# A change to a kernel

A Trainium2 kernel in raw Bass. Each change is traced through the code before it is run; then its result is given, and at the end why.

## The inputs

From the reference program:

~~~python
D_MODEL = 1024
BATCH = 1
SEQ = 256
DEPTH = 1
CHUNK = 64
Q_BLOCK = 128
N_MEM = 256
EPS = 1e-6
HG_HEADS = 4
HG_DK = 128
HG_DV = 128
HG_WIDTH = HG_HEADS * HG_DK
FOX_HEADS = 8
FOX_DH = 64
FOX_WIDTH = FOX_HEADS * FOX_DH
MEM_HEADS = 4
MEM_DH = 128
MEM_WIDTH = MEM_HEADS * MEM_DH
N_BRANCH = 3
D_FF = 2816
CONV_W = 3
IN_SPLITS = (HG_WIDTH, HG_WIDTH, HG_WIDTH, HG_WIDTH,
             FOX_WIDTH, FOX_WIDTH, FOX_WIDTH, FOX_HEADS,
             MEM_WIDTH, N_BRANCH * D_MODEL)
IN_COLS = 4 * HG_WIDTH + 3 * FOX_WIDTH + FOX_HEADS + MEM_WIDTH + N_BRANCH * D_MODEL
HEAD_DIM = 64
N_DIFF_HEADS = (D_MODEL // 2) // (2 * HEAD_DIM)
N_DIL_HEADS = (D_MODEL // 2) // HEAD_DIM
DIFF_WIDTH = N_DIFF_HEADS * 2 * HEAD_DIM
DIL_WIDTH = N_DIL_HEADS * HEAD_DIM
MIX_WIDTH = DIFF_WIDTH + DIL_WIDTH
D_FF_2 = 256 * ((8 * D_MODEL // 3 + 255) // 256)
DILATED_CONFIGS = ((128, 1), (512, 4), (2048, 16))
NUM_BUCKETS = 32
MAX_DISTANCE = 2048
_drawn_inputs = setup_inputs
def setup_inputs(seed=0):
    out = dict(first_inputs(seed))
    for name, value in second_inputs(seed + 1).items():
        if name != "x":
            out[name + "_2"] = value
    return out
def setup_inputs(seed=0):
    import zlib
    import numpy as np
    out = dict(_drawn_inputs(seed))
    spreads = {}
    factors = {'norm_mix_g': 3.459,
     'norm_mem_g': 8.0,
     'hgrn_lb_logits': 8.0,
     'hgrn_norm_g': 6.749,
     'fox_f_bias': 3.678,
     'fox_q_norm_g': 8.0,
     'fox_k_norm_g': 8.0,
     'mem_q_norm_g': 8.0,
     'mem_k_norm_g': 8.0,
     'norm_ffn_g': 11.135,
     'ffn_conv_b': 15.35,
     'ffn1_norm_2': 10.194,
     'lambda_q1_2': 200.0,
     'lambda_k2_2': 200.0,
     'ffn2_norm_2': 30.248,
     'mix_norm_2': 8.0,
     'lambda_k1_2': 64.0,
     'lambda_q2_2': 3.655,
     'subln_gain_2': 64.0,
     'rel_bias_2': 24.784}
    for name, (base, spread) in spreads.items():
        noise = np.random.default_rng([zlib.crc32(name.encode()), seed]).standard_normal(out[name].shape)
        drawn = base * np.exp(spread * noise) if base else spread * noise
        out[name] = __import__('jax').numpy.asarray(drawn.astype(out[name].dtype))
    for name, factor in factors.items():
        out[name] = (out[name] * factor).astype(out[name].dtype)
    return out
~~~

## The kernel

This version passes the check below. Parts that the changes do not touch are left out, as marked.

~~~python
import concourse.bass as bass
from concourse import mybir
from concourse.alu_op_type import AluOpType as ALU
from contextlib import ExitStack
F32 = mybir.dt.float32
F32R = mybir.dt.float32r
U8 = mybir.dt.uint8
I32 = mybir.dt.int32
ACT = mybir.ActivationFunctionType
AXX = mybir.AxisListType.X
EPS = 1e-6
ROOT = 1024 ** -0.5
BIG = 1e30
FF = 2816
HALVES = (1, 2, 4, 8, 16, 32, 64)
LEVELS = [[(b, 32, a, 32 - a) for b in range(0, 128, 32)] for a in HALVES[:5]] + [
    [(b, 32, 32, 32) for b in (0, 64)], [(0, 64, 64, 64)]]
C_ID, C_TRI, C_CM, C_FS = 0, 128, 256, 512
# ... lines 19 to 21 left out
EIGHT = tuple(range(8))
# ... lines 23 to 31 left out
    def take(self):
        self.n += 1
        return self.banks[(self.n - 1) % len(self.banks)]
class Tiles:
    def __init__(self):
        self.at, self.full, self.free = {}, [0] * 8, [0] * 8
    def take(self, key, b, full=True):
        before = self.free[b]
        self.full[b] += full
        self.free[b] += 1
        self.at[key] = (b, self.full[b], self.free[b])
        return before
class Count:
    def __init__(self, sem):
        self.sem, self.n = sem, 0
    def next(self):
        self.n += 1
        return self.sem, 1
    def now(self):
        return self.sem, self.n
# ... lines 52 to 59 left out
def cols(w, a, n=256):
    return w[0][:, a:a + n]
def block(w, r, nr, a, n):
    return w[0][r:r + nr, a:a + n]
def wide_units(k, w):
    return [(("wo", k, c, r), block(w, 512 * r, 512, 512 * c, 512)) for c in (1, 0) for r in (0, 1)]
def row_halves(name, w, a):
    return [((name, r), block(w, 512 * r, 512, a, 512)) for r in range(2)]
def weight_plan(I):
    w_in, w_in2 = I["w_in"], I["w_in_2"]
    plan = [("ff", cols(w_in, 3584, 8))]
    plan += [(("hf", u), cols(w_in, 512 + 256 * u)) for u in range(2)]
# ... lines 72 to 78 stand in the diff
    branches = [[(("br", bi, u), block(I[name], 0, 512, 512 * u, 512)) for u in range(2)]
                for bi, name in enumerate(("w_br_hgrn", "w_br_fox", "w_br_mem"))]
    plan += branches[0][:1]
    plan += [(("mk", u), cols(I["mem_kv_w"], 256 * u)) for u in range(2)]
    plan += row_halves("mv", I["mem_kv_w"], 512)
    plan += branches[0][1:] + branches[1] + branches[2]
    plan += wide_units(1, I["w_out"])
    plan += ffn_plan(0, I["ffn_w_up"], 0, I["ffn_w_up"], FF, I["ffn_w_down"])
    plan += ffn_plan(1, I["ffn1_w_gate_2"], 0, I["ffn1_w_up_2"], 0, I["ffn1_w_down_2"])
    for name, u, a in (("qa", 0, 0), ("ka", 0, 512), ("va", 0, 1024), ("qa", 1, 0), ("ka", 1, 512), ("va", 1, 1024),
                       ("qb", 0, 1536), ("kb", 0, 2048), ("qb", 1, 1536), ("kb", 1, 2048), ("vb", 0, 2560), ("vb", 1, 2560)):
        plan += [((name, u), cols(w_in2, a + 256 * u))]
    plan += wide_units(4, I["w_out_2"])
    plan += ffn_plan(2, I["ffn2_w_gate_2"], 0, I["ffn2_w_up_2"], 0, I["ffn2_w_down_2"])
    return plan
# ... lines 94 to 97 left out
def build(nc, plan, I, out):
    ctx = ExitStack()
    with ctx:
        def sb(name, n, dt=F32, parts=128):
            return ctx.enter_context(nc.sbuf_tensor(name, [parts, n], dt))
        def sem(name):
            return ctx.enter_context(nc.semaphore(name))
# ... lines 105 to 113 left out
        BIGT = sb("BIGT", 6144)
# ... lines 115 to 117 left out
        P = [sb(f"P{i}", 512) for i in range(2)]
# ... lines 119 to 124 left out
        ps = ctx.enter_context(nc.psum_tensor("ps", [128, 4096], F32))
        bank = [ps[:, 512 * i:512 * i + 512] for i in range(8)]
# ... lines 127 to 131 left out
        raw_in = [sem(f"raw_in{i}") for i in range(NR)]
        first_in = [sem(f"first_in{p}") for p in range(5)]
        w1_in = [sem(f"w1_in{p}") for p in range(2)]
        x_in, c_in, gt_in, vt_in, fb_in, lam_in, masks_in, mem_in, mt_in, gain_in, bias_in, out_st = (
            sem(n) for n in ("x_in", "c_in", "gt_in", "vt_in", "fb_in", "lam_in", "masks_in", "mem_in", "mt_in", "gain_in",
                             "bias_in", "out_st"))
        xt_hi, xt_lo, mt_hi, mt_lo = (sem(n) for n in ("xt_hi", "xt_lo", "mt_hi", "mt_lo"))
        w0_hi, w0_lo, w1_hi, w1_lo = (sem(n) for n in ("w0_hi", "w0_lo", "w1_hi", "w1_lo"))
        ps_full = [sem(f"ps_full{b}") for b in range(8)]
        ps_free = [sem(f"ps_free{b}") for b in range(8)]
        w_hi, w_lo, turn_hi, down_done, half_done = (sem(n) for n in ("w_hi", "w_lo", "turn_hi", "down_done", "half_done"))
        turn_lo_half = sem("turn_lo_half")
        rstd_made, diag_made, ones_set = (sem(n) for n in ("rstd_made", "diag_made", "ones_set"))
        sq_made = sem("sq_made")
        a_seq, v_seq, p_seq = sem("a_seq"), sem("v_seq"), sem("p_seq")
        f_sig, q_sig, q_made, g_sig, g_made = (sem(n) for n in ("f_sig", "q_sig", "q_made", "g_sig", "g_made"))
        am_clear, near_placed = sem("am_clear"), sem("near_placed")
        lb_sub, lb_exp, steps_set = sem("lb_sub"), sem("lb_exp"), sem("steps_set")
        lam_mul, lam_sum, lam_exp, lam_made = (sem(n) for n in ("lam_mul", "lam_sum", "lam_exp", "lam_made"))
        f_made, k_made, f_ln = (sem(n) for n in ("f_made", "k_made", "f_ln"))
        dec_sub, dec_exp, dec_mul = (sem(n) for n in ("dec_sub", "dec_exp", "dec_mul"))
        ch_sub, ch_exp, ch_mul = (sem(n) for n in ("ch_sub", "ch_exp", "ch_mul"))
        ho_sq, ho_sum, ho_rs, ya_made = (sem(n) for n in ("ho_sq", "ho_sum", "ho_rs", "ya_made"))
        lg_neg, lg_abs, lg_exp, lg_one, lg_ln, lf_made = (
            sem(n) for n in ("lg_neg", "lg_abs", "lg_exp", "lg_one", "lg_ln", "lf_made"))
        fk_made, fq_made = (sem(n) for n in ("fk_made", "fq_made"))
        lf_clear = sem("lf_clear")
        mem_sq, mem_rs, gate_sig = (sem(n) for n in ("mem_sq", "mem_rs", "gate_sig"))
        h_sq, h_sum, h_made = (sem(n) for n in ("h_sq", "h_sum", "h_made"))
# ... lines 161 to 167 stand in the diff
        fin_pre, fin_root = sem("fin_pre"), sem("fin_root")
        ident = C[:, C_ID:C_ID + 128]
        tri = C[:, C_TRI:C_TRI + 128]
        cm = C[:, C_CM:C_CM + 256]
# ... lines 172 to 177 left out
        QA, KA = BIGT[:, 4096:5120], BIGT[:, 5120:6144]
        QB, KB = Q, K
        ROW = (slice(0, 64), slice(64, 128))
        first = BIGT[:, 0:4096].rearrange("p (k s n) -> p k s n", s=2, n=256)
        merged, times = BIGT[:, 0:2048], K[:, 0:256]
# ... lines 183 to 204 left out
        def bias_map(i):
            kind, h = MAPS2[i][0], MAPS2[i][1]
            n = 2 * h + MAPS2[i][2] if kind == "diff" else 8 + h
            return BIGT[:, n * 256:n * 256 + 256]
        U = {key: i for i, (key, _) in enumerate(plan)}
        NU = len(plan)
        tiles = Tiles()
        at = tiles.at
        unit_end = {}
        turn_no, first_half = {}, {}
        half_count = [0]
        def full(key):
            return ps_full[at[key][0]], at[key][1]
        def free(key):
# ... lines 219 to 224 stand in the diff
            return plan[i][1]
        def hT_at(k):
            return hTh[:, k * 256:k * 256 + 256], hTl[:, k * 256:k * 256 + 256]
        def x_first(k):
# ... lines 229 to 270 left out
        def pe_program(pe):
            W, T = Banks(0, 1), Banks(2, 3, 4, 5)
            WF, UP = Banks(0, 1, 6, 7), Banks(0, 6)
            def take(key, b, filled=True):
                before = tiles.take(key, b, filled)
                if before:
                    pe.wait_ge(ps_free[b], before)
                return bank[b]
            def weights(i):
                pe.wait_ge(w_lo, i + 1)
            def three(o, lw, rw, ks, first, last, ready=None):
                (lh, ll), (rh, rl) = lw, rw
                for k in ks:
                    for j, (l, r) in enumerate(((lh, rh), (lh, rl), (ll, rh))):
                        if j == 0 and ready is not None and ready(k) is not None:
                            pe.wait_ge(*ready(k))
                        ins = pe.matmul(o, l(k), r(k), start=first and k == ks[0] and j == 0,
                                        stop=last and k == ks[-1] and j == 2)
                return ins
            def wide(o, lh, ks, first, ready=None):
                for k in ks:
                    if ready is not None:
                        pe.wait_ge(*ready(k))
# ... lines 294 to 298 left out
            def weight_left(i, n, o):
                s = i % NS
                return (lambda k: wh[s][:, k * n + o:k * n + o + 128], lambda k: wl[s][:, k * n + o:k * n + o + 128])
# ... lines 302 to 304 left out
            def weight_wide(i, r):
                s = i % NS
                return (lambda k: wh[s][:, (k - 4 * r) * 512:(k - 4 * r) * 512 + 512],
                        lambda k: wl[s][:, (k - 4 * r) * 512:(k - 4 * r) * 512 + 512])
            def left(src, m):
                return (lambda k: src(k)[0][:, m * 128:m * 128 + 128], lambda k: src(k)[1][:, m * 128:m * 128 + 128])
            def right(src):
                return (lambda k: src(k)[0], lambda k: src(k)[1])
            def rows_out(key, banks, mid=None):
                i, b = U[key], banks.take()
                t = take(key, b)
                weights(i)
                for m in range(2):
                    ins = three(t[:, m * 256:m * 256 + 256], weight_left(i, 256, m * 128), right(hT_at),
                                EIGHT, True, True)
                    if m == 0 and mid:
                        mid()
                ins.then_inc(ps_full[b], 1)
                unit_end[i] = full(key)
# ... lines 324 to 326 left out
            def up_each(*keys):
                for key in keys:
                    b, ts = take_two(key)
# ... lines 330 to 335 left out
                    ins.then_inc(ps_full[b], 1)
                    unit_end[U[key]] = full(key)
            def up_both(*keys):
                bs, ts = [0, 0], [None, None]
# ... lines 340 to 361 left out
            def toks_halves(name, banks, mids):
                bs = [banks.take(), banks.take()]
                for r in range(2):
                    i = U[name, r]
                    weights(i)
                    for m in range(2):
                        t = bank[bs[m]] if r else take((name, m), bs[m])
                        ins = three(t[:, :], left(hT_at, m), weight_wide(i, r), EIGHT[4 * r:4 * r + 4], r == 0, r == 1)
                        if r:
                            ins.then_inc(ps_full[bs[m]], 1)
                        elif m == 1:
                            ins.then_inc(half_done, 1)
                            half_count[0] += 1
                            unit_end[i] = (half_done, half_count[0])
                        if (r, m) in mids:
                            mids[r, m]()
                unit_end[i] = full((name, 1))
# ... lines 379 to 425 left out
            def up_pair(keys, k):
                bs, ts = [0, 0], [None, None]
# ... lines 428 to 431 left out
                def lows(j, ks, last):
# ... lines 433 to 435 left out
                    if last:
                        ins.then_inc(ps_full[bs[j]], 1)
# ... lines 438 to 458 left out
            ts = [take(("hf", 0, m), bs[m]) for m in range(2)]
            weights(i_ff)
            for n, ks in enumerate(PIECES):
# ... lines 462 to 464 left out
                if n == 4:
                    ins.then_inc(ps_full[b_ff], 1)
                pe.wait_ge(*((w0_lo, n + 1) if n < 4 else (w_lo, i + 1)))
                for m in range(2):
                    ins = three(ts[m][:, 0:256], weight_left(i, 256, m * 128), right(hT_at), ks, n == 0, n == 4)
                    if n == 4:
                        ins.then_inc(ps_full[bs[m]], 1)
# ... lines 472 to 479 left out
            ins.then_inc(ps_full[b], 1)
# ... lines 481 to 484 left out
            def forget_turn():
# ... lines 486 to 490 left out
                ins.then_inc(ps_full[b], 1)
            toks_halves("hi", WF, {(0, 0): forget_turn})
            def own_products():
# ... lines 494 to 501 left out
                ins.then_inc(ps_full[b], 1)
            def level_products(n):
# ... lines 504 to 511 left out
                ins.then_inc(ps_full[b], 1)
            def cross_products():
# ... lines 514 to 519 left out
                ins.then_inc(ps_full[b], 1)
            def hgrn_out():
                for m in range(2):
# ... lines 523 to 529 left out
                    for h in range(4):
                        o = t[:, h * 128:h * 128 + 128]
                        iv = [Iv[:, j * 512 + h * 128:j * 512 + h * 128 + 128] for j in range(2)]
                        if m == 1:
# ... lines 534 to 547 stand in the diff
            pe.matmul(t[:, 0:128], diag[:, 0:128], tri, start=True, stop=True)
            pe.matmul(t[:, 128:256], diag[:, 0:128], ones[:, :], start=True, stop=False)
            pe.matmul(t[:, 128:256], diag[:, 128:256], tri, start=False, stop=True).then_inc(ps_full[b], 1)
            def score_operands(a, i, m, n):
# ... lines 552 to 556 left out
            def scores(a, i):
# ... lines 558 to 573 left out
                ins.then_inc(ps_full[b], 1)
            def pair_scores(i):
                bs = [T.take(), T.take()]
                ts = [take(("s", 1, i + j), bs[j]) for j in range(2)]
# ... lines 578 to 583 left out
                for m in range(2):
                    x, z = cuts(1, i)[m]
                    for j in range(2):
                        ins = pe.matmul(ts[j][:, x:z], q[ROW[j], c + m * 128:c + m * 128 + 128], k[ROW[j], c:c + z - x],
                                        start=True, stop=True)
                        if m == 1:
                            ins.then_inc(ps_full[bs[j]], 1)
            def turns(a, i):
                b = T.take()
                t = take(("t", a, i), b)
                if a and i < 8:
                    pe.wait_ge(comb_made, i + 1)
                    src = combined(i // 2)
                else:
                    pe.wait_ge(share_made, shares_at(a, i))
                    src = P[i % 2]
# ... lines 600 to 602 left out
                ins.then_inc(ps_full[b], 1)
# ... lines 604 to 654 left out
                    elif v % 2 == 0:
                        pair_values(a, v)
                if t is not None:
                    turns(a, t)
# ... lines 659 to 675 stand in the diff
                toks_out(key, W)
            pe.wait_ge(ya_made, 2)
            for p in range(2):
                turn(("rd", p), Sg, p, 512)
            toks_out(("fq", 1), W)
            head_turn("fq", 0, E0)
            head_turn("fk", 0, E1)
            toks_out(("fk", 1), W, mid=lambda: step(0, 0))
            step(0, 1)
            toks_out(("fv", 1), W, mid=lambda: step(0, 2, 0))
# ... lines 686 to 702 left out
            toks_out(("mk", 1), W)
            toks_halves("mv", W, {(0, 0): lambda: head_turn("mk", 0, E1), (0, 1): lambda: step(0, 8),
# ... lines 705 to 707 left out
            branch(0, 1, 0, yT_at)
            step(0, 10, 9)
            branch(0, 1, 1, yT_at)
            step(0, 11, None, [8])
            branch(1, 0, 0, hT_at, lambda k: free(("fo", k // 2)) if k % 2 == 0 else None)
            step(0, None, 10, [9])
            branch(1, 0, 1, hT_at)
            step(0, None, 11, [10])
# ... lines 716 to 724 stand in the diff
            def stretch(key, t, m, ks):
                ins = three(t[:, :], left(yhT_at, m), weight_wide(U[key], key[3]), ks, ks[0] == 0, ks[-1] == 7)
                if ks[-1] == 7:
                    ins.then_inc(ps_full[at["out", key[1], key[2], m][0]], 1)
                if m == 1 and ks[-1] == 7:
                    unit_end[U[key]] = full(("out", key[1], key[2], 1))
                elif m == 1 and ks[-1] == 3:
                    ins.then_inc(half_done, 1)
                    half_count[0] += 1
                    unit_end[U[key]] = (half_done, half_count[0])
            def second_half(k):
                ts = begin_half(k, 0)
                weights(U["wo", k, 0, 0])
                for m in range(2):
                    stretch(("wo", k, 0, 0), ts[m], m, EIGHT[:4])
                norm_turn(k, 2)
                norm_turn(k, 3)
                weights(U["wo", k, 0, 1])
                for m in range(2):
# ... lines 744 to 755 stand in the diff
            acc = (4, 5, 2, 3)
            def down_part(f, j, n, t=None, c=0, w=512):
                i, m, nh, o = U["down", f, j], n % 2, n // 2, j % 2 * 512
                fresh = t is not None or j == 0
                if t is None:
                    t = take(("acc", f, n), acc[n]) if j == 0 else bank[acc[n]]
                return three(t[:, 0:w], (lambda k: yTh[:, o + k * 256 + m * 128:o + k * 256 + m * 128 + 128],
# ... lines 763 to 768 left out
            def ffn(f, k, k_next):
# ... lines 770 to 792 left out
                for n in (2, 3, 0, 1):
                    down_part(f, 10, n).then_inc(ps_full[acc[n]], 1)
# ... lines 795 to 799 left out
            def last_units(f):
# ... lines 801 to 809 left out
                down_part(f, 10, 2).then_inc(ps_full[acc[2]], 1)
                down_part(f, 10, 0).then_inc(ps_full[acc[0]], 1)
                down_part(f, 9, 3)
                down_part(f, 10, 3).then_inc(ps_full[acc[3]], 1)
                down_part(f, 9, 1).then_inc(ps_full[acc[1]], 1)
                unit_end[U["down", f, 9]] = full(("acc", f, 1))
                b0 = UP.take()
                for h in range(2):
                    b = b0 + h
                    t = take(("last", h), b)
                    down_part(f, 10, 1, t, 256 * h, 256).then_inc(ps_full[b], 1)
# ... lines 821 to 846 left out
            ts = begin_half(4, 1, W)
# ... lines 848 to 862 left out
        def act_program(act):
            seq = Count(a_seq)
            hi_next = [0]
            def hi_to(i):
                while hi_next[0] <= min(i, NU - 1):
                    j = hi_next[0]
                    hi_next[0] += 1
                    n = width(j)
                    if j >= NS:
                        act.wait_ge(*unit_end[j - NS])
                    act.wait_ge(*raw_ready(j))
                    act.activation(wh[j % NS][:, 0:n], raw[j % NR][:, 0:n], ACT.Copy).then_inc(w_hi, 1)
            def begin(key, ahead=2):
                hi_to(U[key] + ahead)
# ... lines 877 to 880 left out
            def values_hi(key, done, hi, p):
                act.wait_ge(pv_done, done)
                act.activation(hi[:, p * 512:p * 512 + 512], bank[at[key][0]][:, :], ACT.Copy).then_inc(turn_hi, 1)
# ... lines 884 to 889 left out
            def squares(k, half, ready=()):
                for m in range(2):
                    if ready:
                        act.wait_ge(*ready[m])
# ... lines 894 to 896 left out
                    act.activation(E0[:, m * 512:m * 512 + 512], X[:, m * 1024 + half * 512:m * 1024 + half * 512 + 512],
                                   ACT.Square, scale=ROOT, accum_out=stat[k][0][:, 2 * half + m:2 * half + m + 1]).then_inc(sq_made, 1)
            def toks_scaled(dst, key, rs, n=256):
                act.wait_ge(*full(key))
                t = bank[at[key][0]]
                act.activation(dst[:, 0, :], t[:, 0:n], ACT.Copy, scale=rs[:, 0:1]).then_inc(*seq.next())
                act.activation(dst[:, 1, :], t[:, n:2 * n], ACT.Copy, scale=rs[:, 1:2]).then_inc(*emptied(key))
            def half_scaled(dst, name, m, rs):
                act.wait_ge(*full((name, m)))
                act.activation(dst[:, m * 512:m * 512 + 512], bank[at[name, m][0]][:, :], ACT.Copy,
                               scale=rs[:, m:m + 1]).then_inc(*emptied((name, m)))
            def gained_hi(ks, g, src, made):
                for k in ks:
                    act.activation(hTh[:, k * 256:k * 256 + 256], src(k), ACT.Copy, scale=gain_col(g, k)).then_inc(made, 1)
            def norm_turns(k, hold):
# ... lines 912 to 914 left out
                act.wait_ge(*unit_end[hold])
                for p in (0, 1):
                    turn_hi_gained(("n", k, p), p, k)
            rs0, mrs = stat[0][1], mstat[1]
            act.dma_start(GT[:, :], I["gains"]).then_inc(gt_in, 16)
            act.wait_ge(ones_set, 1)
            act.activation(lams, ones[:, 0:2], ACT.Copy).then_inc(*seq.next())
            act.wait_ge(gt_in, 16)
            for n, ks in enumerate(PIECES):
                act.wait_ge(first_in[n], 16)
                gained_hi(ks, 0, x_first, xt_hi)
                if n == 0:
                    act.activation(wh[0][:, 0:64], GT[:, 48:112], ACT.Copy).then_inc(w_hi, 1)
                act.activation(first_wide(wh[1], ks), first[:, ks[0]:ks[-1] + 1, 1, :],
                               ACT.Copy).then_inc(*((w0_hi, 1) if n < 4 else (w_hi, 1)))
            for p in range(2):
                c = slice(p * 1024, p * 1024 + 1024)
                act.wait_ge(w1_in[p], 16)
                act.activation(wh[2][:, c], raw[2][:, c], ACT.Copy).then_inc(*((w_hi, 1) if p else (w1_hi, 1)))
# ... lines 934 to 950 left out
            for m in range(2):
                half_scaled(Sg, "hg", m, rs0)
# ... lines 953 to 959 left out
            toks_scaled(v3(ffx), "fft", rs0, 8)
# ... lines 961 to 963 left out
            act.activation(ffa, ffa, ACT.Ln).then_inc(lg_ln, 1)
            act.wait_ge(f_made, 1)
            act.activation(E1, E0, ACT.Ln).then_inc(f_ln, 1)
# ... lines 967 to 979 stand in the diff
                for m in range(2):
                    if half or m:
# ... lines 982 to 995 stand in the diff
                                       ACT.Copy).then_inc(near_placed, 1)
                    for j in range(4):
                        gate_sigmoid(j)
                elif u == 8:
# ... lines 1000 to 1005 stand in the diff
                elif u == 10:
# ... lines 1007 to 1012 stand in the diff
                n = HEADS.index((name, u))
                d = v3(dst)[:, :, u * 256:u * 256 + 256]
                toks_scaled(d, (name, u), src)
# ... lines 1016 to 1020 left out
            def exps(a, i):
# ... lines 1022 to 1029 left out
                for m in range(2):
                    x, z = cuts(a, i)[m]
                    c = slice(2 * i + m, 2 * i + m + 1)
                    act.activation(P[i % 2][:, x:z], t[:, x:z], ACT.Exp, bias=mn[:, c], scale=-1.0,
                                   accum_out=den[:, c]).then_inc(*(emptied(key) if m else seq.next()))
# ... lines 1035 to 1067 left out
            act.wait_ge(*unit_end[U["mq", 1]])
# ... lines 1069 to 1083 left out
            for m in range(2):
                half_scaled(Vm, "mv", m, mrs)
            begin(("br", 0, 1))
            act.wait_ge(*unit_end[U["mv", 1]])
# ... lines 1088 to 1090 left out
            exps(0, 11)
            begin(("br", 1, 0))
            begin(("br", 1, 1))
            for p in range(2):
# ... lines 1095 to 1108 stand in the diff
                begin(("wo", k, 0, 0))
                act.wait_ge(*x_ready(k, 3))
                squares(k, 1)
                act.wait_ge(*unit_end[U["wo", k, 1, 0] - 1])
                for p in (2, 3):
                    turn_hi_gained(("n", k, p), p, k)
                begin(("wo", k, 0, 1))
            def norm_pair(key, k):
                hi_to(U[key] + 1)
# ... lines 1118 to 1124 stand in the diff
            def second_sums(key):
                n, (_, t) = up_no(key), sums(key)
                act.wait_ge(*full(key))
                if n >= 2:
                    act.wait_ge(*free(up_key(n - 2) + ("x",)))
                act.activation(v3(crossed_out(n)), t, ACT.Copy).then_inc(cross_made, 1)
            def ffn(f, k, yT_free, k_next):
                for j in range(11):
# ... lines 1133 to 1135 left out
                    if j == 0:
                        hi_to(U[keys[0]] + 1)
                        norm_turns(k, U["wo", k, 0, 1] if k == 1 or k == 4 else U["up", k - 2, 10, 1])
# ... lines 1139 to 1149 left out
                    if f == 0:
# ... lines 1151 to 1157 left out
                        if 2 <= j < 6:
                            act.wait_ge(bias_in, 32)
                            piece = BIGT[:, j * 1024 - 2048:j * 1024 - 1024]
                            act.activation(piece, piece, ACT.Copy, scale=-1.0).then_inc(bias_neg, 1)
# ... lines 1162 to 1170 left out
                    if j >= 2:
                        act.wait_ge(*unit_end[U["down", f, j - 2]])
                    elif j == 0:
                        act.wait_ge(*unit_end[yT_free])
                    act.activation(yTh[:, j % 2 * 512:j % 2 * 512 + 512], g[:, :], ACT.Copy).then_inc(y_hi, 1)
                if k_next is not None:
# ... lines 1177 to 1179 left out
                    act.wait_ge(*unit_end[U["down", f, 9] - 1])
# ... lines 1181 to 1219 left out
            act.wait_ge(*unit_end[U["down", 1, 10]])
# ... lines 1221 to 1226 left out
            act.wait_ge(*unit_end[U["vb", 1]])
# ... lines 1228 to 1262 left out
        def dve_program(dve):
            seq = Count(v_seq)
            lo_next = [0]
            def lo_to(i):
                while lo_next[0] <= min(i, NU - 1):
                    j = lo_next[0]
                    lo_next[0] += 1
                    n = width(j)
                    dve.wait_ge(w_hi, j + 1)
                    dve.tensor_tensor(wl[j % NS][:, 0:n], raw[j % NR][:, 0:n], wh[j % NS][:, 0:n].bitcast(F32),
                                      ALU.subtract).then_inc(w_lo, 1)
            def lo_half(j, part):
                c = slice(part * 1024, part * 1024 + 1024)
                if part == 0:
                    dve.wait_ge(w_hi, j + 1)
                else:
                    lo_next[0] = j + 1
                dve.tensor_tensor(wl[j % NS][:, c], raw[j % NR][:, c], wh[j % NS][:, c].bitcast(F32),
                                  ALU.subtract).then_inc(*((w_lo, 1) if part else seq.next()))
            def begin(key, ahead=2):
                lo_to(U[key] + ahead)
# ... lines 1284 to 1347 left out
            def rows_scaled(dst, key, scale=None):
                o, i = v3(dst), v3(bank[at[key][0]][:, :])
                dve.wait_ge(*full(key))
                if scale is None:
                    ins = dve.tensor_tensor(o, i, by_token(2), ALU.mult)
                else:
                    ins = dve.scalar_tensor_tensor(out=o, in0=i, scalar=scale, in1=by_token(2), op0=ALU.mult, op1=ALU.mult)
                ins.then_inc(*emptied(key))
            def gained_lo(ks, g, src, hi_made, made):
                for k in ks:
                    c = slice(k * 256, k * 256 + 256)
                    dve.wait_ge(hi_made, k + 1)
                    dve.scalar_tensor_tensor(out=hTl[:, c], in0=src(k), scalar=gain_col(g, k), in1=hTh[:, c].bitcast(F32),
                                             op0=ALU.mult, op1=ALU.subtract).then_inc(made, 1)
            for n, ks in enumerate(PIECES):
                gained_lo(ks, 0, x_first, xt_hi, xt_lo)
                if n == 0:
                    dve.wait_ge(w_hi, 1)
                    dve.tensor_tensor(wl[0][:, 0:64], GT[:, 48:112], wh[0][:, 0:64].bitcast(F32), ALU.subtract).then_inc(w_lo, 1)
                dve.wait_ge(*((w0_hi, n + 1) if n < 4 else (w_hi, 2)))
                dve.tensor_tensor(first_wide(wl[1], ks), first[:, ks[0]:ks[-1] + 1, 1, :], first_wide(wh[1], ks).bitcast(F32),
                                  ALU.subtract).then_inc(*((w0_lo, 1) if n < 4 else (w_lo, 1)))
            for p in range(2):
                c = slice(p * 1024, p * 1024 + 1024)
                dve.wait_ge(*((w_hi, 3) if p else (w1_hi, 1)))
                dve.tensor_tensor(wl[2][:, c], raw[2][:, c], wh[2][:, c].bitcast(F32),
                                  ALU.subtract).then_inc(*((w_lo, 1) if p else (w1_lo, 1)))
            lo_next[0] = 3
            dve.wait_ge(*full("ff"))
            dve.tensor_copy(F2[0:8, 0:256], bank[at["ff"][0]][0:8, 0:256]).then_inc(*emptied("ff"))
# ... lines 1378 to 1400 left out
            dve.tensor_tensor(lbe[:, 0:4], L0, lbm, ALU.subtract).then_inc(lb_sub, 1)
            dve.tensor_tensor(lbe[:, 4:8], L1, lbm, ALU.subtract).then_inc(lb_sub, 1)
# ... lines 1403 to 1425 left out
            def level_sub(n):
                half = HALVES[n]
# ... lines 1428 to 1431 left out
                dve.tensor_tensor(v[:, :, 0, :], end, g[:, :, 0, :], ALU.subtract).then_inc(dec_sub, 1)
                if half < 64:
                    dve.tensor_tensor(v[:, :, 1, :], g[:, :, 1, :], end, ALU.subtract).then_inc(dec_sub, 1)
# ... lines 1435 to 1441 left out
            def near_out(key, n, a):
                mk = masks[:, n * 32 + a:n * 32 + 32].unsqueeze(1).to_broadcast([128, 8, 32 - a])
                dve.wait_ge(*full(key))
                dve.copy_predicated(heads(Near, 8)[:, :, a:32], mk,
                                    heads(bank[at[key][0]][:, 0:256], 8)[:, :, a:32]).then_inc(*emptied(key))
            def level_out(n):
# ... lines 1448 to 1453 left out
                for x, w, a, z in LEVELS[n]:
                    dve.tensor_copy(heads(Am[x:x + w, :], 8)[:, :, x + a:x + a + z],
                                    heads(bank[at[key][0]][x:x + w, 0:8 * w], 8)).then_inc(
                                        *(emptied(key) if x == LEVELS[n][-1][0] else seq.next()))
            dve.wait_ge(f_ln, 1)
            dve.wait_ge(steps_set, 2)
            dve.tensor_tensor_scan(G, Vt[:, :], E1, 0.0, ALU.mult, ALU.add).then_inc(*seq.next())
# ... lines 1461 to 1467 stand in the diff
            def chunk_sub():
                g4, e4 = (x.rearrange("p (h c b) -> p h c b", h=4, b=64) for x in (G, E1))
                last = [g4[:, :, c, 63:64] for c in range(4)]
                dve.tensor_tensor(c01.unsqueeze(2), last[0], last[1], ALU.add).then_inc(*seq.next())
                dve.wait_ge(*seq.now())
                dve.wait_ge(*full(("lv", 5)))
                dve.tensor_tensor(e4[:, :, 0, :], c01.unsqueeze(2).to_broadcast([128, 4, 64]), g4[:, :, 0, :],
                                  ALU.subtract).then_inc(ch_sub, 1)
                dve.tensor_tensor(e4[:, :, 1, :], last[1].to_broadcast([128, 4, 64]), g4[:, :, 1, :],
                                  ALU.subtract).then_inc(ch_sub, 1)
# ... lines 1478 to 1490 left out
            def hgrn_scaled():
                dve.wait_ge(ho_rs, 1)
                dve.wait_ge(g_made, 2)
                for m in range(2):
                    s = Sg[:, m * 512:m * 512 + 512]
                    dve.tensor_tensor(heads(P[m][:, :], 4), heads(bank[6 + m][:, :], 4),
                                      hoy[:, 4 * m:4 * m + 4].unsqueeze(2).to_broadcast([128, 4, 128]),
                                      ALU.mult).then_inc(*emptied(("ho", m)))
# ... lines 1499 to 1508 stand in the diff
                    level_out(u - 1)
                    level_mul(u)
                elif u == 7:
# ... lines 1512 to 1523 stand in the diff
            dve.wait_ge(*free("fcum"))
            def head_sum(name, u, sq, ss, n):
                dve.wait_ge(h_sq, HEADS.index((name, u)) + 1)
                dve.tensor_reduce(ss[:, head_cols(name, u)], sq.rearrange("p (a d) -> p a d", d=n), AXX,
                                  ALU.add).then_inc(h_sum, 1)
            def head_out(name, u, dst, gain_col, scale):
                key = ("ht", name, u)
                dve.wait_ge(*full(key))
                dve.tensor_scalar(dst[:, u * 512:u * 512 + 512], bank[at[key][0]][:, :], gain_col, scale, ALU.mult,
                                  ALU.mult).then_inc(*emptied(key))
            def fox_out(name, u, dst, scale):
                key = ("ht", name, u)
                dve.wait_ge(*full(key))
                for j in range(2):
                    r = ROW[j]
                    dve.tensor_scalar(dst[j][r, u * 512:u * 512 + 512], bank[at[key][0]][r, :], col(name)[r], scale,
                                      ALU.mult, ALU.mult).then_inc(*(emptied(key) if j else seq.next()))
# ... lines 1541 to 1553 left out
            def combine(h):
# ... lines 1555 to 1561 left out
                for m in range(2):
                    x, z = cuts(1, i)[m]
                    dve.scalar_tensor_tensor(out=combined(h)[:, x:z], in0=P[1][:, x:z], scalar=c[:, m:m + 1], in1=P[0][:, x:z],
                                             op0=ALU.mult, op1=ALU.subtract).then_inc(comb_made, 1)
# ... lines 1566 to 1585 left out
            def copies(a, i):
# ... lines 1587 to 1594 left out
                dve.tensor_copy(turned(a, i)[:, 0:n], bank[at[key][0]][:, 0:n]).then_inc(*emptied(key))
            def gated(bi, u, half):
                p = 2 * u + half
                key = ("br", bi, u, half)
                g = BIGT[:, bi * 2048 + p * 512:bi * 2048 + p * 512 + 512]
                d = merged[:, p * 512:p * 512 + 512]
                dve.wait_ge(*full(key))
                dve.tensor_tensor(g, bank[at[key][0]][:, :], g, ALU.mult).then_inc(*emptied(key))
                if bi == 2:
                    dve.wait_ge(*free(key))
                    dve.wait_ge(mrg_fox, p + 1)
                    dve.tensor_tensor(d, d, g, ALU.add).then_inc(mrg_all, 1)
# ... lines 1607 to 1682 left out
            gated(0, 1, 1)
            guards(0, 11)
            shares(0, 10)
            gated(1, 0, 0)
            copies(0, 10)
            shares(0, 11)
            begin(("br", 1, 0))
            gated(1, 0, 1)
            copies(0, 11)
            gated(1, 1, 0)
            begin(("br", 1, 1))
            for p in range(2):
                turn_lo_part(("mo", p), hTh[:, 1024:2048], hTl[:, 1024:2048], p)
            gated(1, 1, 1)
# ... lines 1697 to 1714 stand in the diff
                        xs, key = X[:, m * 1024 + c * 512:m * 1024 + c * 512 + 512], ("out", k, c, m)
                        dve.wait_ge(*full(key))
                        dve.tensor_tensor(xs, xs, bank[at[key][0]][:, :], ALU.add).then_inc(*emptied(key))
                for r in range(2):
                    begin(("wo", k, 1, r))
                x_half(1)
                begin(("wo", k, 0, 0))
                for p in (2, 3):
                    turn_lo_gained(("n", k, p), p, k)
                begin(("wo", k, 0, 1))
                x_half(0)
            def x_part(f, n, scale):
# ... lines 1727 to 1729 left out
                dve.scalar_tensor_tensor(out=xs, in0=bank[at["acc", f, n][0]][:, :], scalar=scale, in1=xs, op0=ALU.mult,
                                         op1=ALU.add).then_inc(*emptied(("acc", f, n)))
            def ffn(f, k, scale, k_next):
                for j in range(11):
# ... lines 1734 to 1775 left out
                    if f == 0 and 6 <= j < 8:
                        dve.wait_ge(bias_neg, 4)
                        piece = heads(BIGT[:, j * 1024 - 4096:j * 1024 - 3072], 4)
                        dve.tensor_tensor(piece, piece, times.unsqueeze(1).to_broadcast([128, 4, 256]),
                                          ALU.subtract).then_inc(bias_made, 1)
                    o = j % 2 * 512
                    dve.wait_ge(y_hi, n + 1)
                    dve.tensor_tensor(yTl[:, o:o + 512], g[:, :], yTh[:, o:o + 512].bitcast(F32),
                                      ALU.subtract).then_inc(y_lo, 1)
# ... lines 1785 to 2066 left out
def laid_out(inputs):
    import numpy as np
    I = {name: np.asarray(a) for name, a in inputs.items()}
    c, masks, row, times, log_times = constants()
    weights = weight_plan(I)
    plan = [(key, w.shape[0] // 128 * w.shape[1]) for key, w in weights]
# ... lines 2073 to 2098 left out
def kernel(**inputs):
# ... lines 2100 to 2103 left out
    plan, laid = laid_out(inputs)
# ... lines 2105 to 2112 left out
~~~

## The check

Each version is built for the chip and then run in the instruction-level simulator with its race detector on. The run must end, and the outputs must be finite and agree with the reference within bounds. A version can fail by a data race, a semaphore race, a deadlock, NaN or inf, wrong values, a read of memory that it has not written, or a refusal by the build. The simulator fills memory that was never written with NaN and refuses most reads of bytes that still belong to an earlier tile.

## Change 1, to the kernel above

~~~diff
--- before.py
+++ after.py
@@ -72,7 +72,8 @@
     plan += [(("hq", u), cols(w_in, 256 * u)) for u in range(2)]
     plan += row_halves("hg", w_in, 1536)
     plan += row_halves("hi", w_in, 1024)
-    plan += [(("gate", u), cols(w_in, 4104 + 256 * u)) for u in range(12)]
+    for c in range(6):
+        plan += row_halves(("gate", c), w_in, 4104 + 512 * c)
     for u in range(2):
         plan += [((name, u), cols(w_in, a + 256 * u)) for name, a in (("fq", 2048), ("fk", 2560), ("fv", 3072))]
     plan += [(("mq", u), cols(w_in, 3592 + 256 * u)) for u in range(2)]
@@ -161,7 +162,7 @@
         guard, pv_done, comb_made, share_made = sem("guard"), sem("pv_done"), sem("comb_made"), sem("share_made")
         bias_neg, bias_made = sem("bias_neg"), sem("bias_made")
         oa_sq, oa_sum, oa_done, sub_made = (sem(n) for n in ("oa_sq", "oa_sum", "oa_done", "sub_made"))
-        mrg_fox, mrg_all, m_hi, m_lo = (sem(n) for n in ("mrg_fox", "mrg_all", "m_hi", "m_lo"))
+        mrg_fox, mrg_all, m_hi = (sem(n) for n in ("mrg_fox", "mrg_all", "m_hi"))
         cross_made, up_made, act_made = (sem(n) for n in ("cross_made", "up_made", "act_made"))
         cv_in, cv_out, ff_act, ff_y, y_hi, y_lo = (sem(n) for n in ("cv_in", "cv_out", "ff_act", "ff_y", "y_hi", "y_lo"))
         fin_sq, fin_hn, fin_rs, fin_a, fin_v = (sem(n) for n in ("fin_sq", "fin_hn", "fin_rs", "fin_a", "fin_v"))
@@ -219,6 +220,8 @@
             return ps_free[at[key][0]], at[key][2]
         def emptied(key):
             return ps_free[at[key][0]], 1
+        def gate_unit(u):
+            return U[("gate", u // 2), u % 2]
         def raw_ready(i):
             return raw_in[i % NR], 16 * (i // NR)
         def width(i):
@@ -534,14 +537,18 @@
                             pe.matmul(o, Ax[:, h * 128:h * 128 + 128], iv[0], start=True, stop=False)
                         ins = pe.matmul(o, Am[:, (2 * h + m) * 128:(2 * h + m) * 128 + 128], iv[m], start=m == 0, stop=True)
                     ins.then_inc(ps_full[6 + m], 1)
-            for u in range(12):
-                rows_out(("gate", u), WF if u < 8 else W, mid=cross_products if u == 10 else None)
+            def levels_after(u):
                 if u == 0:
                     own_products()
                 elif u < 8:
                     level_products(u - 1)
                 elif u == 10:
                     hgrn_out()
+            for c in range(6):
+                mids = {(0, 1): lambda: levels_after(2 * c), (1, 1): lambda: levels_after(2 * c + 1)}
+                if c == 5:
+                    mids[0, 0] = cross_products
+                toks_halves(("gate", c), WF if c < 4 else W, mids)
             b = T.take()
             t = take("fcum", b)
             pe.wait_ge(lf_made, 4)
@@ -659,17 +666,20 @@
             def head_turn(name, u, src):
                 pe.wait_ge(h_made, HEADS.index((name, u)) + 1)
                 turn(("ht", name, u), src, u, 512, False)
-            def branch(bi, u, half, src, ready=None):
+            def branch(bi, u, m, src, ready=None):
                 i, b = U["br", bi, u], W.take()
-                t = take(("br", bi, u, half), b)
-                if half == 0:
+                t = take(("br", bi, u, m), b)
+                if m == 0:
                     weights(i)
-                for m in range(2):
-                    o = (2 * half + m) * 128
-                    ins = three(t[:, m * 256:m * 256 + 256], weight_left(i, 512, o), right(src), EIGHT[:4], True, True,
-                                ready if m == 0 else None)
-                ins.then_inc(ps_full[b], 1)
-                unit_end[i] = full(("br", bi, u, half))
+                three(t[:, :], left(src, m), weight_wide(i, 0), EIGHT[:4], True, True, ready).then_inc(ps_full[b], 1)
+                unit_end[i] = full(("br", bi, u, m))
+            def merged_turn(p):
+                t = take(("mg", p), 6 + p % 2)
+                pe.wait_ge(mrg_all, p // 2 * 2 + 2)
+                for q in range(4):
+                    x = p // 2 * 1024 + q % 2 * 512 + (p % 2 * 2 + q // 2) * 128
+                    ins = pe.transpose(t[:, q * 128:q * 128 + 128], merged[:, x:x + 128], ident)
+                ins.then_inc(ps_full[6 + p % 2], 1)
             def hT_c(k):
                 return hT_at(k + 4)
             for key in (("fq", 0), ("fk", 0), ("fv", 0)):
@@ -716,9 +726,12 @@
             branch(1, 1, 0, hT_at)
             step(0, None, None, [11])
             branch(1, 1, 1, hT_at)
-            for u in range(2):
-                for half in range(2):
-                    branch(2, u, half, hT_c, (lambda k: free(("mo", k // 2)) if k % 2 == 0 else None) if (u, half) == (0, 0) else None)
+            branch(2, 0, 0, hT_c, lambda k: free(("mo", k // 2)) if k % 2 == 0 else None)
+            branch(2, 0, 1, hT_c)
+            branch(2, 1, 0, hT_c)
+            merged_turn(0)
+            merged_turn(1)
+            branch(2, 1, 1, hT_c)
             def begin_half(k, c, banks=T):
                 bs = [banks.take(), banks.take()]
                 return [take(("out", k, c, m), bs[m]) for m in range(2)]
@@ -744,12 +757,15 @@
                     stretch(("wo", k, 0, 1), ts[m], m, EIGHT[4:])
             ts = begin_half(1, 1)
             weights(U["wo", 1, 1, 0])
-            pe.wait_ge(m_lo, 2)
-            for m in range(2):
-                stretch(("wo", 1, 1, 0), ts[m], m, EIGHT[:4])
+            pe.wait_ge(*free(("mg", 0)))
+            pe.wait_ge(*free(("mg", 1)))
+            stretch(("wo", 1, 1, 0), ts[0], 0, EIGHT[:4])
+            merged_turn(2)
+            merged_turn(3)
+            stretch(("wo", 1, 1, 0), ts[1], 1, EIGHT[:4])
             weights(U["wo", 1, 1, 1])
             for n, ks in enumerate(((4, 5), (6, 7))):
-                pe.wait_ge(m_lo, 3 + n)
+                pe.wait_ge(*free(("mg", 2 + n)))
                 for m in range(2):
                     stretch(("wo", 1, 1, 1), ts[m], m, ks)
             second_half(1)
@@ -967,13 +983,14 @@
             begin(("hi", 1))
             for m in range(2):
                 half_scaled(Iv, "hi", m, rs0)
-            begin(("gate", 0))
+            hi_to(gate_unit(0) + 2)
             def level(n):
                 act.wait_ge(dec_sub, 2 * n + 2)
                 act.activation(E[n % 2], E[n % 2], ACT.Exp).then_inc(dec_exp, 1)
             def gate_sigmoid(j):
                 g = BIGT[:, j * 1024:j * 1024 + 1024]
-                act.wait_ge(*free(("gate", 2 * j + 1)))
+                for m in range(2):
+                    act.wait_ge(*free((("gate", j), m)))
                 act.activation(g, g, ACT.Sigmoid).then_inc(gate_sig, 1)
             def mem_squares(half):
                 act.wait_ge(mem_in, 16)
@@ -982,14 +999,21 @@
                         act.wait_ge(mem_sq, 2 * half + m)
                     act.activation(Vm[:, 0:512], Hn[:, m * 1024 + half * 512:m * 1024 + half * 512 + 512], ACT.Square,
                                    accum_out=mstat[0][:, 2 * half + m:2 * half + m + 1]).then_inc(mem_sq, 1)
+            def gate_out(u):
+                c, m = u // 2, u % 2
+                half_scaled(BIGT[:, c * 1024:c * 1024 + 1024], ("gate", c), m, rs0)
             level(0)
             for u in range(12):
-                begin(("gate", u))
+                hi_to(gate_unit(u) + 2)
+                if u >= 2 and u % 2 == 0 and u < 8:
+                    gate_out(u - 1)
                 if u in (5, 6):
                     mem_squares(u - 5)
                 if 1 <= u <= 6:
                     level(u)
                 elif u == 7:
+                    gate_out(6)
+                    gate_out(7)
                     act.wait_ge(*free(("lv", 4)))
                     for x in range(0, 128, 32):
                         act.activation(heads(Am[x:x + 32, :], 8)[:, :, x:x + 32], heads(Near[x:x + 32, :], 8),
@@ -1000,6 +1024,8 @@
                     act.wait_ge(ch_sub, 4)
                     act.activation(E1, E1, ACT.Exp).then_inc(ch_exp, 1)
                 elif u == 9:
+                    gate_out(8)
+                    gate_out(9)
                     act.wait_ge(*full("ax"))
                     act.wait_ge(lam_made, 1)
                     act.activation(Ax[:, :], bank[at["ax"][0]][:, :], ACT.Copy).then_inc(*emptied("ax"))
@@ -1007,6 +1033,9 @@
                     for m in range(2):
                         act.wait_ge(*full(("ho", m)))
                         act.activation(P[m][:, :], bank[6 + m][:, :], ACT.Square).then_inc(ho_sq, 1)
+                if u in (1, 3, 5, 11):
+                    gate_out(u - 1)
+            gate_out(11)
             for j in (4, 5):
                 gate_sigmoid(j)
             def head_norm(name, u, src, dst, sq):
@@ -1095,14 +1124,16 @@
                 values_hi(("mo", p), values_at(0, 9 + 2 * p), hTh[:, 1024:2048], p)
             def merged_hi(p):
                 h = (hTh if p > 1 else yTh)[:, p % 2 * 512:p % 2 * 512 + 512]
-                act.wait_ge(mrg_all, p + 1)
+                act.wait_ge(*full(("mg", p)))
                 act.wait_ge(*unit_end[U["br", 1, 1] if p > 1 else U["br", 0, 1]])
-                act.activation(h, merged[:, p * 512:p * 512 + 512], ACT.Copy).then_inc(m_hi, 1)
+                act.activation(h, bank[6 + p % 2][:, :], ACT.Copy).then_inc(m_hi, 1)
             begin(("br", 2, 0))
+            begin(("br", 2, 1))
             merged_hi(0)
-            begin(("br", 2, 1))
-            for p in (1, 2, 3):
-                merged_hi(p)
+            merged_hi(1)
+            begin(("wo", 1, 1, 0))
+            merged_hi(2)
+            merged_hi(3)
             def project(k):
                 for r in range(2):
                     begin(("wo", k, 1, r))
@@ -1118,7 +1149,7 @@
                 norm_turns(k, U["wo", k, 0, 1] if k in (1, 4) else U["up", k - 2, 10, 1])
                 hi_to(U[key] + 3)
             def toeplitz():
-                act.wait_ge(m_lo, 4)
+                act.wait_ge(*free(("mg", 3)))
                 act.dma_start(BIGT[:, 0:4096], I["bias"]).then_inc(bias_in, 16)
                 act.wait_ge(pv_done, 12)
                 act.dma_start(times, I["times"]).then_inc(bias_in, 16)
@@ -1461,7 +1492,7 @@
             lo_to(U["hi", 1] + 2)
             dve.wait_ge(*seq.now())
             level_sub(0)
-            lo_to(U["gate", 0] + 2)
+            lo_to(gate_unit(0) + 2)
             level_mul(0)
             dve.wait_ge(masks_in, 16)
             dve.wait_ge(am_clear, 2)
@@ -1499,10 +1530,9 @@
                     dve.wait_ge(*free(("ho", m)))
                     dve.tensor_tensor(s, s, P[m][:, :], ALU.mult).then_inc(ya_made, 1)
             for u in range(12):
-                lo_to(U["gate", u] + (1 if u else 2))
+                lo_to(gate_unit(u) + (1 if u else 2))
                 if 1 <= u < 7:
                     level_sub(u)
-                rows_scaled(BIGT[:, u * 512:u * 512 + 512], ("gate", u))
                 if u == 0:
                     near_out("kq", 0, 0)
                 elif u < 7:
@@ -1512,12 +1542,12 @@
                     level_out(6)
                 elif u == 8:
                     chunk_sub()
-                    lo_to(U["gate", u] + 2)
+                    lo_to(gate_unit(u) + 2)
                     chunk_mul()
                 elif u == 10:
                     hgrn_sums()
                 if u:
-                    lo_to(U["gate", u] + 2)
+                    lo_to(gate_unit(u) + 2)
             hgrn_scaled()
             dve.wait_ge(*full("fcum"))
             dve.tensor_copy(F2[:, :], bank[at["fcum"][0]][:, 0:256]).then_inc(*emptied("fcum"))
@@ -1697,18 +1727,18 @@
             def merged_lo(p):
                 h, l = (x[:, p % 2 * 512:p % 2 * 512 + 512] for x in ((hTh, hTl) if p > 1 else (yTh, yTl)))
                 dve.wait_ge(m_hi, p + 1)
-                dve.tensor_tensor(l, merged[:, p * 512:p * 512 + 512], h.bitcast(F32), ALU.subtract).then_inc(m_lo, 1)
+                dve.tensor_tensor(l, bank[6 + p % 2][:, :], h.bitcast(F32), ALU.subtract).then_inc(*emptied(("mg", p)))
             begin(("br", 2, 0))
             gated(2, 0, 0)
+            begin(("br", 2, 1))
             gated(2, 0, 1)
+            gated(2, 1, 0)
             merged_lo(0)
-            gated(2, 1, 0)
             merged_lo(1)
+            gated(2, 1, 1)
+            begin(("wo", 1, 1, 0))
             merged_lo(2)
-            gated(2, 1, 1)
-            lo_half(U["br", 2, 1] + 2, 0)
             merged_lo(3)
-            lo_half(U["br", 2, 1] + 2, 1)
             def project(k):
                 def x_half(c):
                     for m in range(2):
~~~

### Trace

1. The diff, hunk by hunk.
 - Plan: 12 `("gate", u)` units become 12 `(("gate", c), r)` units.
 - Semaphores: `m_lo` goes.
 - `gate_unit` maps u to the new key.
 - PE gates: `rows_out` becomes `toks_halves`, with level work in `mids`.
 - PE `branch`: tokens become the stationary side. `merged_turn` is new, in banks 6 and 7.
 - PE branch 2: `merged_turn(0)` and `(1)` are interleaved.
 - PE first `wo` unit: waits on `free(("mg", p))` replace those on `m_lo`; turns 2 and 3 are interleaved.
 - ACT: `gate_out` evacuates gates; `gate_sigmoid` waits on two tiles; `merged_hi` reads PSUM; `toeplitz` waits on `free(("mg", 3))`.
 - DVE: `rows_scaled` for gates goes; `merged_lo` reads PSUM; begins are reordered.

2. Unit shapes and keys. An old unit is 1024 rows by 256, or 8·256 = 2048 per partition. A new one is 512 rows by 512, or 4·512 = 2048. There are 12 either way, so later indices hold. `row_halves` makes keys `(name, r)` with name `("gate", c)`, and `U[name, r]` in `toks_halves` and `U[("gate", u // 2), u % 2]` both match. u=0 gives (gate 0, 0); u=7 gives (gate 3, 1); u=11 gives (gate 5, 1).

3. Do the lambdas capture a late `c`? `mids[r, m]()` is called inside `toks_halves` in the same trip, so c=0 gives `levels_after(0)`, then `(1)`. At c=5, `cross_products` runs at (0,0), `hgrn_out` at (0,1). The order own, lv 0 to 6, cross, out is kept.

4. Gate values. `left(hT_at, m)` puts tokens on partitions with 512 columns free. `half_scaled` applies `rs[:, m:m + 1]`, one factor per token, and writes `BIGT[c*1024 + m*512 ...]`. `gated(bi, u, half)` reads `bi * 2048 + (2u+half) * 512`. With c = 2·bi+u and half = m these are equal: bi=2, u=1, m=1 gives 5632 both ways. The branch product uses `left(src, m)` and `weight_wide(i, 0)`, giving token block m by columns 512u, in matching layout. Its 512 fp32 fill exactly one bank.

5. Is every gate evacuated once, before its sigmoid? ACT trips: u=1 out 0; u=2 out 1; u=3 out 2; u=4 out 3; u=5 out 4; u=6 out 5; u=7 out 6 and 7; u=9 out 8 and 9; u=11 out 10, then 11. All twelve occur. `gate_sigmoid(0..3)` follows out 7 at u=7, and waits `free` of both m tiles, which covers both writes of its 1024 columns. The same-engine read after write therefore has a semaphore.

6. Can PE and ACT lock over gate banks? c=0 and c=1 consume the four WF banks. c=2 needs outs 0 and 1, at ACT u=1 and 2. ACT `level(1)` before out 0 needs `dec_sub` 4 from DVE u=1, and DVE u=0 needs only early products such as `own_products` at c=0 (0,1). c=3 needs outs 2 and 3 at u=3 and 4; `level(3)` and its DVE subtraction depend on earlier products, which PE issued before c=3. c=4 on banks 0 and 1 needs at worst outs 6 and 7 at ACT u=7, placed before that trip's `lv` 4 wait; PE finishes c=3's accumulation before `level_products(6)`. c=5 needs outs 8 and 9: ACT u=9 does both ahead of `full("ax")`, which PE produces after c=5's first take. That ordering is essential and is present. ACT u=8 needs `ch_sub` 4, based on lv 5 and 6, already issued.

7. Weight slots through c. NS is left out; three slots is the tightest case for `ahead=2`. Then `hi_to(gate_unit(u)+2)` waits for unit u−1's end. For r=0 that is `half_done`, incremented before the (0,1) mid; for r=1 it is `full`, before the (1,1) mid. At u=11 it needs c=5's `half_done`, which precedes `hgrn_out`. It resolves.

8. DVE lost `rows_scaled`, with its wait on PE. Could `level_sub(u)` or `level_mul(u)` now overrun operands PE still reads? In trip u−1 DVE ran `level_out(u-2)`, which consumes lv u−2, before `level_sub(u)` rewrites E[u%2]; in trip u `level_out(u-1)` precedes `level_mul(u)`. For `copy_predicated` and Near, the printed `near_out` waits `full(key)`. Lines 1428 to 1431 and the head of `level_out` are left out; the printed consumption of each product supplies the order.

9. ACT now writes BIGT over `first`, read earlier by DVE. Does anything order that? `full` of gate 0 follows PE work that waited `w_lo`, `w0_lo` and the x splits, whose increments sit on those DVE reads. Ordered.

10. `merged_turn` indexing. p=0 reads merged at 0, 512, 128, 640, making chunk 0 tokens 0 and 1, then chunk 1 tokens 0 and 1. p=3 reads 1024+256, 1024+768, 1024+384, 1024+896: chunks 6 and 7. That gives k·256+token order, so destinations yT (p 0, 1) and hT (p 2, 3) serve chunks 0–3 and 4–7. The reads wait `mrg_all` 2 for p<2 and 4 otherwise, and DVE increments it in p order 0, 1, 2, 3.

11. Banks 6 and 7. `take` waits for earlier tiles to empty. ACT reads after `full`, increments `m_hi`; DVE waits `m_hi` p+1, reads, then empties. The PSUM page of the Trainium skill forbids two engines in one bank and quadrant at once, reads included; `m_hi` separates the readers. p=2 retakes bank 6 after mg 0 is emptied. `merged_lo` has one PSUM input, as VectorE permits.

12. Lock in the merge chain? PE: (2,0,0), (2,0,1), (2,1,0), turns 0 and 1, (2,1,1). DVE: gated 0, begin, gated 1, gated 2, lo 0, lo 1, gated 3, begin `wo`, lo 2, lo 3. (2,1,0) uses the bank gated 0 frees; its weights need ACT's `begin(("br", 1, 1))`, ahead of `merged_hi(0)`. The turns need gated 1, which needs (2,0,1) and `mrg_fox` 2, and DVE's begin before it needs ACT's `begin(("br", 2, 1))`, placed ahead of `merged_hi(0)`. (2,1,1) reuses the bank of gated 1. ACT's `begin(("wo", 1, 1, 0))` needs branch (2,1) ended, which PE reaches without ACT's hi 2. Turns 2 and 3 need gated 3 and emptied mg 0 and 1. No cycle.

13. Overwrites. yTh still waits `unit_end` of branch (0,1), hTh that of (1,1). `toeplitz` overwrites merged after `free(("mg", 3))`, which follows mg 3's transposes and, as the skill's TensorE page states that matmuls complete in program order, mg 0 to 2 as well. PE waits `free` of mg 0 and 1 before chunks 0–3, mg 2 before 4–5, mg 3 before 6–7.

14. Remaining doubt: unseen users of `m_lo` or old gate keys cannot be judged. The riskiest new access is the two-reader use of banks 6 and 7, closed by `dve.wait_ge(m_hi, p + 1)` and the `emptied(("mg", p))` increment. No fault was found, so the forecast is that this version passes.

Verdict before the run: it passes the check (chance of passing: 83 in 100).

### Result

The version passed the check. It also gave the right result on a Trainium2 chip.

## Why change 1 passed

A near version deadlocked:

~~~text
DeadlockException: Deadlock detected!
simulate(): machine quiescent with 45 timeline(s) still parked — deadlock:
  core 0 I-6530: parked on SemWait { wait: SyncWait { sync_type: semaphore, id: 132, ant_name: Some("ps_full2"), wait_mode: sem_ge_imm, wait_value: Some(4), wait_reg: None }, receive_overhead_ns: 4 }
  core 0 I-7965: parked on SemWait { wait: SyncWait { sync_type: semaphore, id: 182, ant_name: Some("ho_sq"), wait_mode: sem_ge_imm, wait_value: Some(1), wait_reg: None }, receive_overhead_ns: 7 }
[cut]
~~~

From that version to this one:

~~~diff
--- before.py
+++ after.py
@@ -1006,5 +1006,5 @@
             for u in range(12):
                 hi_to(gate_unit(u) + 2)
-                if u >= 2 and u % 2 == 0 and u != 8:
+                if u >= 2 and u % 2 == 0 and u < 8:
                     gate_out(u - 1)
                 if u in (5, 6):
@@ -1025,4 +1025,6 @@
                     act.activation(E1, E1, ACT.Exp).then_inc(ch_exp, 1)
                 elif u == 9:
+                    gate_out(8)
+                    gate_out(9)
                     act.wait_ge(*full("ax"))
                     act.wait_ge(lam_made, 1)
@@ -1032,5 +1034,5 @@
                         act.wait_ge(*full(("ho", m)))
                         act.activation(P[m][:, :], bank[6 + m][:, :], ACT.Square).then_inc(ho_sq, 1)
-                if u in (1, 3, 5, 9, 11):
+                if u in (1, 3, 5, 11):
                     gate_out(u - 1)
             gate_out(11)
~~~

The fragile place is the fifth gate pair's handover to the sixth. For c=4 and c=5, `toks_halves` uses `W = Banks(0, 1)`, so c=5 must retake both banks that c=4 filled. Its first `take` waits until gate output 8 or 9 has left its bank, and only after that product does `mids[0, 0] = cross_products` run and fill "ax".

In the near version, ACT at u=9 ran `act.wait_ge(*full("ax"))` first, with `gate_out(8)` at the end of that trip and `gate_out(9)` at the start of u=10. PE needed the bank from output 8 or 9 before it could produce "ax"; ACT needed "ax" before it would free either. That is a cycle on every schedule.

The message fits: the wait on `ps_full2` for 4 is likely ACT's "ax" wait, as its bank is not printed. The wait on `ho_sq` for 1 is likely DVE's `hgrn_sums`, stranded because ACT never reaches u=10.

This version puts `gate_out(8)` and `gate_out(9)` ahead of the "ax" wait, so PE can always proceed. The rule comes from the code: each wait's increment must be reachable without passing that wait. The deadlock report fits it, and the version with only that order changed passed.

The trace in hindsight. Step 6 decided it: it stated that c=5 needs outputs 8 and 9, that ACT frees both ahead of `full("ax")`, and that "That ordering is essential and is present". The near version's deadlock is that ordering broken.



Step 7 took three slots as the tightest case because NS is left out. Step 8 rested partly on the left-out lines of `level_sub` and the head of `level_out`, and step 9 on unprinted waits for the x splits. Step 14's doubt about remaining users of `m_lo` or the old gate keys is settled: the version built, passed the check and gave the right result on the chip.

To carry over. When evacuation of a rotating PSUM bank moves to another engine's queue, check that each evacuation comes before any wait there on a product that the matmul queue issues only after retaking that bank.
